# A change to a kernel

A Trainium2 kernel in raw Bass. Each change is traced through the code before it is run; then its result is given, and at the end why.

## The inputs

From the reference program:

~~~python
D_MODEL = 2048
BATCH = 1
SEQ = 256
DEPTH = 2
CHUNK = 64
N_A = max(1, DEPTH // 2)
N_B = DEPTH - N_A
EPS = 1e-6
PLE_DIM = 256
D_FF = 4 * D_MODEL
SSM_EXPAND = 2
D_INNER = SSM_EXPAND * D_MODEL
SSM_HEADDIM = 64
SSM_HEADS = D_INNER // SSM_HEADDIM
SSM_GROUPS = 8
SSM_STATE = 128
CONV_W = 4
GN = SSM_GROUPS * SSM_STATE
CONV_DIM = D_INNER + 2 * GN
IN_PROJ_DIM = D_INNER + CONV_DIM + SSM_HEADS
MLA_HEADS = 16
QK_NOPE = 128
QK_ROPE = 64
QK_HEAD = QK_NOPE + QK_ROPE
V_HEAD = 128
Q_LORA = 512
KV_LORA = 512
ROPE_THETA = 10000.0
Q_BLOCK = 128
kernel_name = 'yoco_mamba2_mla_hybrid'
~~~

The reference program's inputs, by name, type and shape:

~~~text
x: float32 [1, 256, 2048]
p: float32 [2, 1, 256, 256]
positions: int32 [1, 256]
ln_mix: float32 [2, 2048]
ln_mlp: float32 [2, 2048]
mlp_w1: float32 [2, 2048, 8192]
mlp_w2: float32 [2, 8192, 2048]
ple_norm: float32 [2, 2048]
ple_gate_w: float32 [2, 2048, 2048]
ple_proj_w: float32 [2, 256, 2048]
ssm_in_w: float32 [1, 2048, 10304]
ssm_conv_w: float32 [1, 4, 6144]
ssm_conv_b: float32 [1, 6144]
ssm_dt_bias: float32 [1, 64]
ssm_a_log: float32 [1, 64]
ssm_d: float32 [1, 64]
ssm_norm: float32 [1, 4096]
ssm_out_w: float32 [1, 4096, 2048]
kv_in_norm: float32 [2048]
w_dkv: float32 [2048, 512]
ckv_norm: float32 [512]
w_kr: float32 [2048, 64]
w_uk: float32 [512, 2048]
w_uv: float32 [512, 2048]
k_nope_norm: float32 [128]
k_rope_norm: float32 [64]
w_dq: float32 [1, 2048, 512]
cq_norm: float32 [1, 512]
w_uq: float32 [1, 512, 3072]
q_nope_norm: float32 [1, 128]
q_rope_norm: float32 [1, 64]
mla_out_w: float32 [1, 2048, 2048]
~~~

## The kernel

This version passes the check below. Parts that the changes do not touch are left out, as marked.

~~~python
import math
from contextlib import ExitStack, contextmanager
from itertools import chain
import numpy as np
import concourse.bass as bass
from concourse import mybir
F32, F32R, BF16, I32 = mybir.dt.float32, mybir.dt.float32r, mybir.dt.bfloat16, mybir.dt.int32
ALU, ACT, AX = mybir.AluOpType, mybir.ActivationFunctionType, mybir.AxisListType
P = 128
TOK, NT = 256, 2
D = 2048
KT = D // P
# ... lines 13 to 22 left out
MH, NOPE, ROPE, VH, LORA = 16, 128, 64, 128, 512
QH = NOPE + ROPE
HALF = ROPE // 2
QUADS, QUAD = 4, 4
# ... lines 27 to 44 left out
class Walk:
# ... lines 46 to 48 left out
    def at(self, name, k, div=1):
        step = self.per.get(name.rstrip("'"), 0) // div
        return k // div if self.i is None or not step else self.i * step + k // div
    def tick(self, name):
        k = self.k.get(name, 0)
        self.k[name] = k + 1
        return k
    def now(self, name, less=0):
        return self.at(name, self.k.get(name, 0) - less)
# ... lines 58 to 78 left out
def trunk_kernel(nc, x, p, positions, ln_mix, ln_mlp, mlp_w1, mlp_w2, ple_norm, ple_gate_w, ple_proj_w,
# ... lines 80 to 83 left out
    with ctx:
# ... lines 85 to 88 left out
        NH = NT * QUAD
        h = sb("h", [P, NT, D])
        xa_both = sb("xa", [P, KT, 2, TOK], F32R)
        xa = xa_both[:, :, 0], xa_both[:, :, 1]
        ya = sb("ya_hi", [P, KT, TOK], F32R), sb("ya_lo", [P, KT, TOK], F32R)
        raw = sb("raw", [P, RAW, 2, 512])
        w_hi, w_lo = sb("w_hi", [P, SPL, 2, 512], F32R), sb("w_lo", [P, SPL, 2, 512], F32R)
        pt = sb("pt_hi", [P, 2, TOK], F32R), sb("pt_lo", [P, 2, TOK], F32R)
# ... lines 97 to 102 left out
        cos, sin = sb("cos", [P, NT, HALF]), sb("sin", [P, NT, HALF])
        ssq, rstd = sb("ssq", [P, 6, NT, NB]), sb("rstd", [P, 6, NT])
        power, rstd_sq = sb("power", [P, 7, 16]), sb("rstd_sq", [P, 2, NT])
        r_sb, sq_sb, tmp = sb("r_sb", [P, NT, 512]), sb("sq_sb", [P, NT, 512]), sb("tmp", [P, 4, TOK])
# ... lines 107 to 110 left out
        at = [0]
        def part(*shape):
            n, a = math.prod(shape), at[0]
            at[0] += n
            assert at[0] <= SCRATCH, at
            v = scratch[:, a:a + n]
            if len(shape) == 2:
                return v.rearrange("p (a b) -> p a b", a=shape[0])
            if len(shape) == 3:
                return v.rearrange("p (a b c) -> p a b c", a=shape[0], b=shape[1])
            return v
        bct = part(2, GROUPS, TOK)
        late = at[0]
        dec_all = part(NT * GH * P)
        dec = [dec_all[:, b * GH * P:(b + 1) * GH * P].rearrange("p (h l) -> p h l", h=GH) for b in range(NT)]
        xdt = part(NT, GH, HDIM)
        sz = part(NT, 512)
        bg, cbo, cbd = part(2, TOK), part(P), part(NT, P)
        hqg, gng, gcv, ysum, yroot = part(10, GH), part(4), part(5, 4), part(NT), part(NT)
        xs_t = r_sb[:, :, :].rearrange("p t n -> p (t n)").rearrange("p (a b) -> p a b", a=4)
        y4 = sq_sb[:, :, :].rearrange("p t (h d) -> p t h d", h=GH)
        xw = tmp[:, 0:2, :].rearrange("p a b -> p (a b)").rearrange("p (a b) -> p a b", a=GH)
        carried = tmp[:, 2:4, :].rearrange("p a b -> p (a b)").rearrange("p (a b) -> p a b", a=GH)
        at[0] = 0
        vrows, pos_f, freq = part(4, P), part(NT), part(HALF)
        ang, turns = part(NT, HALF), part(NT, HALF)
        at[0] = late
        pad = [part(NT, HEADS) for _ in range(4)]
        at[0] = 0
        prj, p_sb = part(NT, D), part(NT, PLE)
        at[0] = 0
        qf, sqf = part(NT, QUAD * QH), part(NT, QUAD * QH)
        q8, sq8 = (v.rearrange("p t n -> p (t n)").rearrange("p (n d) -> p n d", d=QH) for v in (qf, sqf))
# ... lines 144 to 154 stand in the diff
        acc_a, acc_b = [ctx.enter_context(nc.psum_tensor(f"acc_{n}", [P, 2, 512], F32)) for n in "ab"]
        bank = [acc_a[:, 0], acc_a[:, 1], acc_b[:, 0], acc_b[:, 1]]
        acc = {"A": bank[0:2], "B": bank[2:4]}
        tp = ctx.enter_context(nc.psum_tensor("tp", [P, 4, TOK], F32))
        mid_both = ctx.enter_context(nc.psum_tensor("mid", [P, 2, 512], F32))
        mid = [mid_both[:, 0], mid_both[:, 1]]
        tflat = tp[:, :, :].rearrange("p a b -> p (a b)")
        ttok = tflat.rearrange("p (t n) -> p t n", t=NT)
        tbank = tflat[:, 0:512]
        halves = {"A": acc_a[:, :, :], "B": acc_b[:, :, :], "M": mid_both[:, :, :],
                  "T": tflat.rearrange("p (b n) -> p b n", b=2)}
        cs_t = sq_sb[0:HEADS, :, 0:P]
        cs_dram = nc.dram_tensor("cumulative", (NT, HEADS * P), F32, kind="Internal").ap()
        dt_t = sq_sb[0:HEADS, 0, 0:TOK]
# ... lines 169 to 171 left out
        mix_psum, rows_psum, dt_psum = bank[3], mid[0], mid[1][0:HEADS, 0:TOK]
        first_tmp = (tmp[:, :, :], k_t, q_t, tmp[:, :, :])
        s_raw = [sem(f"loaded{n}") for n in range(RAW)]
        s_x = [sem(f"x_in{n}") for n in range(NB)]
        S = {n: sem(n) for n in (
# ... lines 177 to 235 left out
            "kt",
            "csq",
            "crs",
            "cn",
# ... lines 240 to 245 stand in the diff
            "qrot",
            "Tq", "qt",
            "sc",
            "mx",
# ... lines 250 to 263 left out
        def _(sp):
            w = Walk(sp)
            def load(view, dst=lambda v: v):
                g = w.tick("G")
                if g >= RAW:
                    sp.wait_ge(S["lo"], w.at("G", g - RAW + 1))
# ... lines 270 to 331 left out
            def q_heads(i):
                for col, cols in ((0, 512), (512, Q2)):
                    for k in range(2):
                        load(uq[:, 2 * k:2 * k + 2, i * (QUAD * QH) + col:i * (QUAD * QH) + col + cols],
# ... lines 336 to 361 left out
        def _(pool):
            w = Walk(pool)
            def own(ins):
                ins.then_inc(S["po"], 1)
                w.tick("po")
                pool.wait_ge(S["po"], w.now("po"))
            values = (-0.5, EPS, 1.0 / D, 1.0 / LORA, 1.0 / NOPE, 1.0 / ROPE)
# ... lines 369 to 372 left out
            pool.memset(power[:, 6, 8:16], 1.0 / ROPE)
# ... lines 374 to 376 left out
            own(pool.memset(amask[:, :], 0.0))
            pool.affine_select(out=ident[:, :], in_=ident[:, :], compare_op=ALU.not_equal, fill=1.0,
                               base=0, pattern=[[-1, P]], channel_multiplier=1).then_inc(S["setup"], 1)
            pool.affine_select(out=identb[:, :], in_=identb[:, :], compare_op=ALU.not_equal, fill=1.0,
                               base=0, pattern=[[-1, P]], channel_multiplier=1)
            pool.affine_select(out=upper[:, :], in_=upper[:, :], compare_op=ALU.is_ge, fill=0.0,
# ... lines 383 to 388 left out
            def rows(column, vec):
# ... lines 390 to 393 left out
            rows(V_MLP, ln_mlp.rearrange("l (a b) -> (l a) b", b=P))
            rows(V_PLE, ple_norm.rearrange("l (a b) -> (l a) b", b=P))
            rows(V_KVIN, row128(kv_in_norm))
            rows(V_CKV, row128(ckv_norm))
            rows(V_CQ, row128(cq_norm[0]))
            rows(V_KN, row128(k_nope_norm))
            rows(V_QN, row128(q_nope_norm[0]))
            taps = ssm_conv_w[0].rearrange("k (a b) -> (k a) b", b=P)
            rows(V_CONV, taps[0:P])
            rows(V_CONV + P, taps[P:CONV_W * CONV_TILES])
            rows(V_CONV + CONV_W * CONV_TILES, row128(ssm_conv_b[0]))
            rows(V_SSM, row128(ssm_norm[0]))
            def root(src, n, dst):
                m = dst.shape[1]
                row = values.index(1.0 / n) if n else 6
                own(pool.tensor_tensor(dst, src, power[:, row, 0:m], ALU.mult))
                own(pool.tensor_tensor(dst, dst, power[:, 1, 0:m], ALU.add))
                return pool.tensor_tensor(dst, dst, power[:, 0, 0:m], ALU.pow)
            def stream_root(n):
                pool.wait_ge(S["sums"], (n + 1) * NB)
                s = ssq[:, n]
                own(pool.tensor_tensor(s[:, :, 0:2], s[:, :, 0:2], s[:, :, 2:4], ALU.add))
                own(pool.tensor_tensor(rstd[:, n], s[:, :, 0], s[:, :, 1], ALU.add))
                last = root(rstd[:, n], D, rstd[:, n])
                if n in (1, 4):
                    own(last)
# ... lines 420 to 426 left out
            with w.rounds(GROUPS, {"po": 2}) as i:
# ... lines 428 to 434 left out
                pool.tensor_copy(bg, bct[:, :, bass.ds(i, 1), :].rearrange("p a o t -> p (a o) t"))
                pool.tensor_copy(hqg, hq[:, :, bass.ds(i * GH, GH)])
                pool.tensor_copy(gng, vt[:, bass.ds(i * 4 + V_SSM, 4)]).then_inc(S["gp"], 1)
                pool.wait_ge(S["ys"], i + 1)
# ... lines 439 to 446 stand in the diff
            for t, (g, v) in zip(table, ((ga, cos), (gb, sin), (gb, cos), (ga, sin))):
                last = pool.tensor_tensor(t, v[:, :, :], g, ALU.mult)
            last.then_inc(S["rope_g"], 1)
            stream_root(3)
# ... lines 451 to 455 left out
            root(small[:, 4:6], ROPE, small[:, 10:12]).then_inc(S["crs"], 1)
# ... lines 457 to 469 left out
        def _(act):
            w = Walk(act)
            def split(cols=512):
                g = w.tick("G")
                act.wait_ge(s_raw[g % RAW], w.at("G", g, RAW) * 16 + 16)
                if g >= SPL:
                    act.wait_ge(S["used"], w.at("G", g - SPL + 1))
                act.activation(w_hi[:, g % SPL, :, 0:cols], raw[:, g % RAW, :, 0:cols], ACT.Copy)\
                    .then_inc(S["hi"], 1)
            def split_gained(col):
                g = w.tick("G")
                act.wait_ge(s_raw[g % RAW], w.at("G", g, RAW) * 16 + 16)
                act.wait_ge(S["used"], w.at("G", g - SPL + 1))
                for k in range(2):
                    last = act.activation(w_hi[:, g % SPL, k], raw[:, g % RAW, k], ACT.Copy,
# ... lines 485 to 495 left out
            def take(dst, pair, signal, func=ACT.Copy, n=None, late=0, root=None):
                def job(before):
                    act.wait_ge(S["used"], w.at("G", before + late))
# ... lines 499 to 501 left out
                    w.tick(signal)
                    last.then_inc(S[signal], 1)
                return job
            def act_hi(dst, src=None, event=None):
                def job(before=None):
                    name = event or "tm"
                    act.wait_ge(S[name], w.at(name, w.tick(name) + 1))
                    w.tick("ahi")
                    act.activation(dst, tmp[:, :, :] if src is None else src, ACT.Copy)\
                        .then_inc(S["ahi"], 1)
                return job
            def squares(src, dst, signal):
                if "junk" in w.busy:
                    name, k = w.busy["junk"]
                    act.wait_ge(S[name], w.at(name, k))
                w.busy["junk"] = signal, w.tick(signal) + 1
                for t in range(NT):
                    last = act.activation(junk[:, t, 0:src(t).free_size()], src(t), ACT.Square, accum_out=dst(t))
                last.then_inc(S[signal], 1)
            def sums(n, blk, event="hadd"):
                def job(before=None):
                    if event == "hadd":
                        act.wait_ge(S["hadd"], w.at("hadd", w.tick("hadd") + 1))
# ... lines 525 to 532 left out
            act.activation(junk[:, 0, 0:16], power[:, 0], ACT.Copy)
            def take_narrow(dst, pair, late=1):
                def job(before):
                    act.wait_ge(S["used"], before + late)
                    src = acc[pair][0][0:HEADS, 0:TOK] if pair else dt_psum
                    act.activation(dst, src, ACT.Copy).then_inc(S["nt"], 1)
                return job
            def rope_sines(before):
                act.wait_ge(S["rope_arg"], 1)
                act.activation(sin[:, :, :], ang, ACT.Sin)
                act.activation(cos[:, :, :], turns, ACT.Sin).then_inc(S["rope"], 1)
# ... lines 544 to 552 left out
            def rows_out(pair, after_x=False):
                rows = take(lambda t: r_sb[:, t], pair, "xr", n=0)
                def job(before):
                    if after_x:
                        act.wait_ge(S["Tb"], w.at("Tb", w.tick("Tb") + 1))
                    rows(before)
                return job
            def conv_first(taps):
                def job(before=None):
                    act.wait_ge(S["Tc"], w.at("Tc", w.tick("Tc") + 1))
                    if taps is gcv:
                        act.wait_ge(S["gc"], w.at("gc", w.tick("gc") + 1))
# ... lines 565 to 571 left out
            def conv_silu(dst):
                def job(before=None):
                    act.wait_ge(S["cv"], w.at("cv", w.tick("cv") + 1))
                    w.tick("si")
                    act.activation(dst, tmp[:, :, :], ACT.Silu).then_inc(S["si"], 1)
# ... lines 577 to 584 left out
            def decays(before=None):
                act.wait_ge(S["sg"], w.at("sg", w.tick("sg") + 1))
                w.tick("ex")
                act.activation(dec_all, dec_all, ACT.Exp, scale=-1.0).then_inc(S["ex"], 1)
            def cb_between(before=None):
                act.wait_ge(S["Tcb"], w.at("Tcb", w.tick("Tcb") + 1))
                w.tick("off")
                act.activation(cbo, tflat[:, P:2 * P], ACT.Copy).then_inc(S["off"], 1)
            def y_sums(before=None):
                act.wait_ge(S["yg"], w.at("yg", w.tick("yg") + 1))
# ... lines 595 to 632 left out
            unit({0: [y_sums], 2: [y_free, act_hi(tiles(ya, 0))],
                  7: [sums(1, 0), act_hi(tiles(xa, 0))]})
            def mlp(layer, pp, first):
                n = 1 + 3 * layer
                def middle(j):
                    def second_term(before):
                        act.wait_ge(S["used"], before)
                        for m, half in enumerate((pp[0] + "M", "T" + pp[1])[j % 2]):
                            w.tick("r")
                            act.activation(k_t[:, 2 * m:2 * m + 2], halves[half][:, :, TOK:2 * TOK], ACT.Copy)                                .then_inc(S["r"], 1)
# ... lines 643 to 653 left out
                for j in range(3):
                    jobs = {5: [sums(n + 1, j), act_hi(tiles(xa, j))]}
# ... lines 656 to 658 left out
            def gates(layer, pp):
# ... lines 660 to 662 left out
                def gate(j):
                    take_gate = take(lambda t: r_sb[:, t], pp[j % 2], "gs", ACT.Sigmoid, n)
                    def job(before):
                        if layer and j:
                            act.wait_ge(S["hadd"], w.at("hadd", w.tick("hadd") + 1))
# ... lines 668 to 673 left out
                jobs[3] = [sums(n, 3), act_hi(tiles(xa, 3))]
# ... lines 675 to 688 left out
            mlp(0, "BA", {1: [sums(1, 1), act_hi(tiles(xa, 1))], 3: [sums(1, 2), act_hi(tiles(xa, 2))],
                          5: [sums(1, 3), act_hi(tiles(xa, 3))]})
            gates(0, "BA")
            def take_c(dst, pair, col):
                def job(before):
# ... lines 694 to 697 left out
                    else:
                        act.wait_ge(S["Tn"], 2)
                        for t in range(NT):
                            last = act.activation(dst(t), tbank[:, t * ROPE:(t + 1) * ROPE], ACT.Copy,
# ... lines 702 to 706 left out
            unit({3: [take_c(lambda t: r_sb[:, t], "B", 0)], 7: [act_hi(tiles(xa, 0))]}, gains=V_KVIN)
# ... lines 708 to 723 left out
                squared(sqf, qf, 2 * i)
            def keys(i, chunks):
                take(lambda t: ktm[:, t], "A", "ev", late=chunks)(start)
            def k_squares(i):
# ... lines 728 to 733 stand in the diff
                act.activation(dst, tp[:, :, :], ACT.Copy, scale=gain).then_inc(S["qt"], 1)
            def q_copy():
                copied(q_t, vt[:, V_QN:V_QN + 1])
            def r_copy():
                copied(qr_t, 1.0)
# ... lines 739 to 749 left out
            def prob_copy():
                act.wait_ge(S["Tpt"], w.tick("Tpt") + 1)
                w.tick("ptc")
                act.activation(prob_t, tflat[:, 0:3 * P], ACT.Copy).then_inc(S["ptc"], 1)
            def out_hi(i, j):
                act_hi(ya[0][:, i * QUAD + j:i * QUAD + j + 1], tflat[:, 512:512 + TOK], "To")()
# ... lines 756 to 760 left out
            splits(1)
            take_c(lambda t: kr_tm[:, t], None, 4)(start)
            act_hi(tiles(xa, 1))()
            splits(1)
# ... lines 765 to 779 stand in the diff
            splits(2)
            k_copy()
            exps(0)
            splits(1)
            q_first(1, "A", 11)
# ... lines 785 to 796 left out
            prob_copy()
            keys(1, 15)
            out_hi(0, 2)
            splits(1)
            prob_copy()
# ... lines 802 to 807 stand in the diff
                    q_copy()
                    values(1, 17)
                    r_copy()
                    splits(2)
                    k_copy()
# ... lines 813 to 834 left out
                splits(1)
                k_squares(i + 1)
                splits(1)
                out_hi(i, 1)
                exps(3)
# ... lines 840 to 845 stand in the diff
                splits(1)
                out_hi(i, 3)
            splits(1)
            q_copy()
# ... lines 850 to 878 left out
            unit({4: [sums(4, 0), act_hi(tiles(xa, 0))], 6: [sums(4, 1), act_hi(tiles(xa, 1))]}, halves=7)
            mlp(1, "AB", {1: [sums(4, 2), act_hi(tiles(xa, 2))], 4: [sums(4, 3), act_hi(tiles(xa, 3))]})
            gates(1, "AB")
        @block.vector
        def _(dve):
            w = Walk(dve)
            def own(ins):
                ins.then_inc(S["dv"], 1)
                w.tick("dv")
                dve.wait_ge(S["dv"], w.now("dv"))
            def on(event, n=None):
                dve.wait_ge(S[event], w.at(event, w.tick(event) + 1))
            def signal(ins, event):
                w.tick(event)
                ins.then_inc(S[event], 1)
            def rest(cols=512):
                g = w.tick("G")
                dve.wait_ge(S["hi"], w.at("G", g + 1))
                dve.tensor_tensor(w_lo[:, g % SPL, :, 0:cols], raw[:, g % RAW, :, 0:cols],
                                  w_hi[:, g % SPL, :, 0:cols].bitcast(F32), ALU.subtract).then_inc(S["lo"], 1)
            def rest_gained(col):
                g = w.tick("G")
                dve.wait_ge(S["hi"], w.at("G", g + 1))
                for k in range(2):
                    last = dve.scalar_tensor_tensor(w_lo[:, g % SPL, k], raw[:, g % RAW, k], vt[:, col + k:col + k + 1],
                                                    w_hi[:, g % SPL, k].bitcast(F32), ALU.mult, ALU.subtract)
# ... lines 905 to 916 left out
            def lo(dst, src=None):
                def job(before=None):
                    on("ahi")
                    signal(dve.tensor_tensor(dst[1], tmp[:, :, :] if src is None else src,
                                             dst[0].bitcast(F32), ALU.subtract), "act")
                return job
            def gain(col, event="Th"):
                def job(before=None):
                    on(event)
                    g = gng if col is None else vt[:, col:col + 4]
                    signal(dve.tensor_tensor(tmp[:, :, :], tp[:, :, :],
                                             g.unsqueeze(2).to_broadcast([P, 4, TOK]), ALU.mult), "tm")
                return job
            def add_scaled(pair, blk, layer):
                def job(before):
                    dve.wait_ge(S["used"], w.at("G", before))
# ... lines 933 to 936 left out
                    signal(last, "hadd")
                return job
            def add(pair, blk, late=0):
                def job(before):
                    dve.wait_ge(S["used"], w.at("G", before + late))
# ... lines 942 to 944 left out
                    signal(last, "hadd")
                return job
            on("Tv")
# ... lines 948 to 1038 left out
            def exponents(before=None):
                dve.wait_ge(S["csb"], w.at("csb", w.tick("csb")) * (16 * NT) + 16 * NT)
# ... lines 1041 to 1109 left out
            def mlp(layer, pp, first):
                def middle(j):
                    def square(before):
                        for m, half in enumerate((pp[0] + "M", "T" + pp[1])[j % 2]):
                            on("r")
                            v = k_t[:, 2 * m:2 * m + 2]
                            signal(dve.tensor_tensor(v, halves[half][:, :, 0:TOK], v, ALU.add), "u")
                        dve.wait_ge(S["u"], w.now("u"))
                        signal(dve.scalar_tensor_tensor(q_t, k_t, 0.0, k_t, ALU.max, ALU.mult), "sq")
# ... lines 1119 to 1129 left out
                for j in range(3):
                    jobs = {3: [add_scaled(pp[j % 2], j, layer)], 5: [gain(V_PLE + 16 * layer + 4 * j)], 6: [lo(tiles(xa, j))]}
# ... lines 1132 to 1134 left out
            def gates(layer, pp):
                def gated(j):
                    def job(before):
                        on("gs")
                        if j == 0:
                            dve.wait_ge(S["pj"], 4 * layer + 4)
                        own(dve.tensor_tensor(r_sb[:, :, :], r_sb[:, :, :], prj[:, :, c512(512 * j)], ALU.mult))
                        v = h[:, :, c512(512 * j)]
                        signal(dve.tensor_tensor(v, v, r_sb[:, :, :], ALU.add), "hadd")
                    return job
                unit({3: [add_scaled(pp[1], 3, layer)]}, halves=4)
                unit({1: [gain(V_PLE + 16 * layer + 12)], 4: [lo(tiles(xa, 3))]})
# ... lines 1147 to 1157 left out
            mlp(0, "BA", {0: [lo(tiles(xa, 0))], 1: [add_out(2), gain(V_MLP + 4), add_out(3)], 2: [lo(tiles(xa, 1))],
                          3: [gain(V_MLP + 8)], 4: [lo(tiles(xa, 2))],
                          5: [gain(V_MLP + 12)], 6: [lo(tiles(xa, 3))]})
# ... lines 1161 to 1166 left out
            def normal_cq(before):
                normalised(r_sb, 6, 1).then_inc(S["cn"], 1)
            def gained_kr(before):
                g = before + 8
                dve.wait_ge(s_raw[g % RAW], w.at("G", g, RAW) * 16 + 16)
                v = narrow(raw[:, g % RAW])
                dve.tensor_tensor(v, v, vt[:, V_KVIN:V_KVIN + KT].unsqueeze(2).to_broadcast([P, KT, ROPE]),
                                  ALU.mult).then_inc(S["krw"], 1)
            unit({4: [normal_cq], 6: [gain(V_CQ)], 7: [lo(tiles(xa, 0)), gained_kr]}, gains=V_KVIN)
            start = w.k["G"]
            dve.wait_ge(S["rope"], 1)
            def rotate(dst, v, cs, sn, a, b):
                dve.tensor_tensor(a, v[0], cs, ALU.mult)
                own(dve.tensor_tensor(b, v[1], sn, ALU.mult))
                own(dve.tensor_tensor(dst[0], a, b, ALU.subtract))
                dve.tensor_tensor(a, v[1], cs, ALU.mult)
                own(dve.tensor_tensor(b, v[0], sn, ALU.mult))
                return dve.tensor_tensor(dst[1], a, b, ALU.add)
# ... lines 1185 to 1187 left out
            qrp4 = qrp.rearrange("p (t n) d -> p t n d", t=NT)
            spread = lambda v: v.unsqueeze(2).to_broadcast([P, NT, QUAD, HALF])
            def rests(n):
                for _ in range(n):
                    rest(Q2 if w.k["G"] - start in SHORT else 512)
            def q_sums():
                on("hs")
                dve.tensor_reduce(small[:, 24:32], sq8[:, :, NOPE:QH], AX.X, ALU.add)
                signal(dve.tensor_reduce(small[:, 16:24], sq8[:, :, 0:NOPE], AX.X, ALU.add), "st")
            def q_rotated():
# ... lines 1198 to 1200 left out
                dve.tensor_tensor(qrp4[:, :, :, HALF:ROPE], b, cb, ALU.mult)
                dve.tensor_tensor(b, b, sb_, ALU.mult)
                own(dve.tensor_tensor(a, a, sa, ALU.mult))
                dve.tensor_tensor(qrp4[:, :, :, 0:HALF], qrp4[:, :, :, 0:HALF], b, ALU.subtract)
                own(dve.tensor_tensor(qrp4[:, :, :, HALF:ROPE], qrp4[:, :, :, HALF:ROPE], a, ALU.add))
            def q_scaled():
                on("qrs")
                signal(dve.scalar_tensor_tensor(qn, qn, SCALE, small[:, 48:56].unsqueeze(2).to_broadcast([P, NH, NOPE]),
                                                ALU.mult, ALU.mult), "qn")
# ... lines 1210 to 1216 stand in the diff
                                         ksq.rearrange("p t (n d) -> p t n d", d=NOPE), AX.X, ALU.add), "st")
            def k_scaled():
                on("qrs")
                signal(dve.tensor_tensor(k8, k8, small[:, 64:72].unsqueeze(2).to_broadcast([P, NH, NOPE]),
                                         ALU.mult), "kn")
            def maxima(j):
                on("sc")
                b = STAT + 8 * (j % 2)
                dve.tensor_reduce(small[:, b + 2:b + 3], mid[j % 2][:, 0:P], AX.X, ALU.max, negate=True)
                signal(dve.tensor_reduce(small[:, b + 3:b + 4], mid[j % 2][:, P:3 * P], AX.X, ALU.max, negate=True), "mx")
            def probabilities(j):
                on("pe")
                b = STAT + 8 * (j % 2)
                own(dve.reciprocal(small[:, b + 6:b + 8], small[:, b + 4:b + 6]))
                v = prob[j % 2]
                dve.tensor_scalar(v[:, 0:P], v[:, 0:P], small[:, b + 6:b + 7], None, ALU.mult)
                signal(dve.tensor_scalar(v[:, P:3 * P], v[:, P:3 * P], small[:, b + 7:b + 8], None, ALU.mult), "pn")
            def out_lo(i, j):
                head = slice(i * QUAD + j, i * QUAD + j + 1)
                lo((ya[0][:, head], ya[1][:, head]), tflat[:, 512:512 + TOK].unsqueeze(1))()
            def out_add(pair, blk, chunks):
                add(pair, blk, chunks)(start)
            rests(3)
            normalised(sq_sb, 8, 2).then_inc(S["cn"], 1)
            rests(2)
            gain(V_CKV)()
            lo(tiles(xa, 1))()
            rests(1)
            own(normalised(kr_tm, 10, 3))
            own(dve.tensor_tensor(kr_tm, kr_tm, bc[:, 4].unsqueeze(1).to_broadcast([P, NT, ROPE]), ALU.mult))
# ... lines 1247 to 1254 stand in the diff
            rests(1)
# ... lines 1256 to 1261 stand in the diff
            maxima(0)
            probabilities(0)
            maxima(1)
            rests(1)
            probabilities(1)
            maxima(2)
            rests(1)
            probabilities(2)
            out_lo(0, 0)
            rests(1)
# ... lines 1272 to 1275 left out
            q_rotated()
            rests(1)
            out_lo(0, 2)
            q_scaled()
            rests(1)
# ... lines 1281 to 1286 stand in the diff
            rests(1)
            for i in (1, 2):
                if i == 2:
                    rests(2)
                maxima(0)
                rests(1)
                probabilities(0)
                maxima(1)
                rests(1)
                probabilities(1)
                maxima(2)
                rests(1)
# ... lines 1299 to 1301 left out
                rests(1)
                q_rotated()
                rests(1)
                maxima(3)
                q_scaled()
                rests(1)
                out_lo(i, 1)
# ... lines 1309 to 1314 stand in the diff
                rests(1)
                out_add("A", 2 * i - 2, 27 + 12 * (i - 1))
                rests(1)
                out_lo(i, 3)
                rests(1)
                out_add("B", 2 * i - 1, 29 + 12 * (i - 1))
            rests(3)
            maxima(0)
            probabilities(0)
            rests(1)
# ... lines 1325 to 1327 left out
            rests(2)
            maxima(2)
            probabilities(2)
            rests(1)
            out_lo(3, 0)
            rests(1)
            out_add("B", 1, 49)
            rests(1)
            maxima(3)
            probabilities(3)
            rests(1)
            out_lo(3, 1)
            rests(2)
            out_lo(3, 2)
            out_add("A", 2, 53)
            rests(2)
            out_lo(3, 3)
            unit({0: [lambda before: out_add("B", 3, 57)], 2: [lambda before: out_add("A", 0, 59)],
                  3: [gain(V_MLP + 16)], 4: [lo(tiles(xa, 0)), lambda before: out_add("B", 1, 61)],
                  5: [gain(V_MLP + 20)], 6: [lo(tiles(xa, 1)), lambda before: out_add("A", 2, 63)]}, halves=7)
            mlp(1, "AB", {0: [gain(V_MLP + 24)], 1: [lo(tiles(xa, 2)), lambda before: add("B", 3, 0)(before)],
                           4: [gain(V_MLP + 28)], 5: [lo(tiles(xa, 3))]})
            gates(1, "AB")
        @block.tensor
        def _(pe):
            w = Walk(pe)
            def hold(banks, event):
                for b in banks:
                    if b in w.busy:
                        name, k = w.busy[b]
                        pe.wait_ge(S[name], w.at(name, k))
# ... lines 1359 to 1361 left out
            def on(event):
                pe.wait_ge(S[event], w.at(event + "'", w.tick(event + "'") + 1))
            def half_chunk(x, tile, pair, first, last, cols=512):
                g = w.tick("G")
                pe.wait_ge(S["lo"], w.at("G", g + 1))
                for k in range(2):
                    for t in range(NT):
                        rows = slice(t * P, t * P + P)
                        dst = acc[pair][t][:, 0:cols]
                        xh, xl = x[0][:, tile + k, rows], x[1][:, tile + k, rows]
# ... lines 1372 to 1390 left out
            def turn_narrow(src, event):
                on("nt")
                hold("T", event)
                for t in range(NT):
                    last = pe.transpose(tbank[:, t * HEADS:(t + 1) * HEADS], src[:, t * P:t * P + P],
                                        ident[0:HEADS, 0:HEADS])
                last.then_inc(S["Tn"], 1)
            def unit(x, pair, event, jobs=None, need=None):
                hold(pair, event)
                for n in range(8):
                    if need and n % 2 == 0:
                        pe.wait_ge(S["act"], w.at("act", need[n // 2]))
# ... lines 1403 to 1405 left out
            def flip(src, per, n, m):
                for j in range(n):
                    for t in range(m):
                        last = pe.transpose(per(j, t), src(j, t), ident[:, :])
                return last
            def feature(j, t):
                return tp[:, j, t * P:t * P + P]
            def turn_h(blk, updates):
                def job():
# ... lines 1415 to 1417 left out
                    flip(lambda j, t: h[:, t, 512 * blk + P * j:512 * blk + P * j + P], feature, 4, NT)\
# ... lines 1419 to 1423 left out
            def turn_x(blk):
# ... lines 1425 to 1428 left out
                flip(src, dst, 4, NT).then_inc(S["Th"], 1)
# ... lines 1430 to 1451 left out
            def turn_rows():
                on("xr")
                hold("T", "cv")
                flip(lambda j, t: r_sb[:, t, P * j:P * j + P], feature, 4, NT).then_inc(S["Tc"], 1)
# ... lines 1456 to 1479 left out
            def turn_y():
                on("yn")
                hold("T", "act")
                flip(lambda j, t: sq_sb[:, t, P * j:P * j + P], feature, 4, NT).then_inc(S["Tyt"], 1)
# ... lines 1484 to 1514 left out
            def mlp(layer, pp, turns, posted):
                def up(j, jobs=None, need=None):
                    for n in range(8):
# ... lines 1518 to 1521 left out
                        for f in range(4):
# ... lines 1523 to 1526 left out
                            for k in range(2):
                                pe.matmul(dst, w_hi[:, g % SPL, k, P * f:P * f + P],
                                          xa_both[:, 2 * n + k].rearrange("p a t -> p (a t)"),
                                          start=n == 0 and k == 0, stop=False)
                        for f in range(4):
                            dst = halves[(pp[0] + "M", "T" + pp[1])[j % 2][f // 2]][:, f % 2]
                            for k in range(2):
                                mm = pe.matmul(dst[:, 0:TOK], w_lo[:, g % SPL, k, P * f:P * f + P],
                                               xa_both[:, 2 * n + k, 0], start=False, stop=n == 7 and k == 1)
# ... lines 1536 to 1538 left out
                def turn_p():
                    pe.wait_ge(S["pin"], 16 * (layer + 1))
                    hold("T", "act")
                    flip(lambda j, t: p_sb[:, t, P * j:P * j + P], feature, 2, NT).then_inc(S["Tp"], 1)
# ... lines 1543 to 1565 left out
                unit(xa, pp[0], "gs", None, [c - 3, c - 2, c, c + 1])
                for n in range(3):
                    unit(xa, pp[(n + 1) % 2], "gs", jobs(n, 3))
# ... lines 1569 to 1572 left out
            def turn_c(n):
                def job():
                    src = (r_sb, sq_sb)[n]
                    pe.wait_ge(S["cn"], n + 1)
                    hold("T", "act")
                    flip(lambda j, t: src[:, t, P * j:P * j + P], feature, 4, NT).then_inc(S["Th"], 1)
# ... lines 1579 to 1582 left out
            def q_heads():
                for pair, cols in (("A", 512), ("B", Q2)):
                    hold(pair, "ev")
                    for k in (0, 2):
                        yield from half_chunk(xa, k, pair, k == 0, k == 2, cols)
            def kv_heads():
                for pair in "AB":
                    hold(pair, "ev")
                    for k in (0, 2):
                        yield from half_chunk(xa, 4 + k, pair, k == 0, k == 2)
# ... lines 1593 to 1601 left out
            steps = chain(ready(act_heads - 1), q_heads(), ready(act_heads), kv_heads(),
                           q_heads(), kv_heads(), q_heads(), kv_heads(),
                           ready(act_heads + QUAD), out_rows(quad_rows[0], (0, 1)), q_heads(), kv_heads(),
                           out_rows(quad_rows[0], (2, 3)), ready(act_heads + 3 * QUAD),
                           out_rows(quad_rows[1], range(NB)))
            def fill(n):
                for _ in range(n):
                    next(steps)
            def turn_heads(src, event):
                on(event)
                hold("TU", "qt")
                flip(lambda j, t: src[:, t, j], feature, QUAD, NT).then_inc(S["Tq"], 1)
# ... lines 1614 to 1616 left out
            def turn_r():
                turn_heads(qrp.rearrange("p (t n) d -> p t n d", t=NT), "qrot")
            def turn_k():
                turn_heads(ktm.rearrange("p t (n d) -> p t n d", d=NOPE), "kn")
            def scores(i, j):
                if j >= 2:
                    pe.wait_ge(S["pe"], QUAD * i + j - 1)
                if j == 0:
                    pe.wait_ge(S["qt"], 3 * i + 3)
                    pe.wait_ge(S["krt"], 1)
                m = mid[j % 2]
                pe.matmul(m[:, 0:3 * P], identb[:, :], amask[:, :], start=True, stop=False)
# ... lines 1629 to 1635 stand in the diff
                hold("T", "ptc")
                for n in range(3):
                    last = pe.transpose(tflat[:, n * P:n * P + P], prob[j % 2][:, n * P:n * P + P], ident[:, :])
                last.then_inc(S["Tpt"], 1)
            def weigh(i, j):
# ... lines 1641 to 1644 left out
                v = [vtm[i % 2][:, t, j * VH:(j + 1) * VH] for t in range(NT)]
                o = tflat[:, 512:512 + TOK]
                pe.matmul(o, v[0], prob_t[:, 0:TOK], start=True, stop=False)
                pe.matmul(o[:, P:TOK], v[1], prob_t[:, TOK:3 * P], start=False, stop=True)\
                    .then_inc(S["To"], 1)
# ... lines 1650 to 1656 stand in the diff
                fill(next(plan))
                turn_r()
                fill(next(plan))
                turn_k()
                fill(next(plan))
                scores(i, 0)
                fill(next(plan))
                scores(i, 1)
                fill(next(plan))
                turn_probabilities(0)
                fill(next(plan))
                scores(i, 2)
                fill(next(plan))
                weigh(i, 0)
                fill(next(plan))
                turn_probabilities(1)
                fill(next(plan))
                scores(i, 3)
                fill(next(plan))
                weigh(i, 1)
                fill(next(plan))
                turn_probabilities(2)
                fill(next(plan))
                weigh(i, 2)
                fill(next(plan))
                turn_probabilities(3)
                fill(next(plan))
                weigh(i, 3)
                fill(next(plan))
            hold("B", "nt")
            narrow_chunk(ya, acc["B"][0][0:HEADS, 0:TOK])
            fill(2)
            turn_narrow(krow_t, "kt")
# ... lines 1690 to 1698 stand in the diff
            attend(3, (2, 2, 2, 2, 2, 2, 2, 2, 2, 2, 2, 2, 2, 2, 2))
            fill(3)
            w.busy["T"] = w.busy["U"]
            pe.wait_ge(S["act"], w.k["act"])
# ... lines 1703 to 1713 left out
def kernel(**inputs):
# ... lines 1715 to 1722 left out
    out = nc.dram_tensor("out_0", (1, TOK, D), F32, kind="ExternalOutput").ap()
# ... lines 1724 to 1726 left out
~~~

## The check

Each version is built for the chip and then run in the instruction-level simulator with its race detector on. The run must end, and the outputs must be finite and agree with the reference within bounds. A version can fail by a data race, a semaphore race, a deadlock, NaN or inf, wrong values, a read of memory that it has not written, or a refusal by the build. The simulator fills memory that was never written with NaN and refuses most reads of bytes that still belong to an earlier tile.

## Change 1, to the kernel above

~~~diff
--- before.py
+++ after.py
@@ -144,11 +144,12 @@
         ktm, vtm = part(NT, 512), [part(NT, 512), part(NT, 512)]
         k_t, q_t = (v[:, :, :].rearrange("p t n -> p (t n)").rearrange("p (a b) -> p a b", a=QUAD)
                     for v in (r_sb, sq_sb))
-        qr_t = tmp[:, :, :]
-        qrp, kr_t = part(NT * QUAD, P), part(TOK)
+        qr_t, kr_t = xa[0][:, 8:12], xa_both[:, 12]
+        qrp = part(NT * QUAD, P)
         prob = [part(3 * P), part(3 * P)]
         prob_t = part(3 * P)
-        kr_tm, krp = part(NT, ROPE), part(NT, P)
+        kr_tm = part(NT, ROPE)
+        krp = vtm[1][:, 0, :].rearrange("p (s t d) -> p s t d", s=2, t=NT)
         krow_t = prob_t[0:ROPE, 0:TOK]
         ksq = sqf[:, :, 0:512]
         table = [part(NT, HALF) for _ in range(4)]
@@ -240,6 +241,8 @@
             "rope_g",
             "Tkr",
             "krt",
+            "kv0", "kh",
+            "qv", "qh",
             "hs",
             "st", "qrs",
             "qn", "kn",
@@ -439,8 +442,6 @@
                 root(ysum, GW, yroot).then_inc(S["yr"], 1)
             for n in (1, 2):
                 stream_root(n)
-            pool.memset(krp, 0.0)
-            pool.memset(qrp, 0.0)
             pool.wait_ge(S["rope"], 1)
             pool.wait_ge(S["loads"], 16 * 6)
             ga, gb = (bc[:, 3, c:c + HALF].unsqueeze(1).to_broadcast([P, NT, HALF]) for c in (0, HALF))
@@ -728,6 +729,9 @@
                 squared(ksq, ktm[:, :, :], 2 * i + 1)
             def values(i, chunks):
                 take(lambda t: vtm[i % 2][:, t], "B", "ev", late=chunks)(start)
+            def r_hi():
+                act.wait_ge(S["qv"], w.at("qv", w.tick("qv") + 1))
+                act.activation(qrp[:, :, ROPE:P].bitcast(F32R), qrp[:, :, 0:ROPE], ACT.Copy).then_inc(S["qh"], 1)
             def copied(dst, gain):
                 act.wait_ge(S["Tq"], w.at("Tq", w.tick("Tq") + 1))
                 w.tick("qt")
@@ -765,15 +769,20 @@
             q_first(0, "A", 3)
             splits(2)
             q_second(0, "B", 5)
+            act.wait_ge(S["kv0"], 1)
+            for c in (0, ROPE):
+                last = act.activation(krp[:, 0, :, c:c + ROPE].bitcast(F32R), krp[:, 1, :, 0:ROPE], ACT.Copy)
+            last.then_inc(S["kh"], 1)
             splits(1)
             q_squares(0)
             act.wait_ge(S["Tkr"], 1)
-            act.activation(kr_t, tflat[:, 0:TOK], ACT.Copy).then_inc(S["krt"], 1)
+            act.activation(kr_t, tbank.rearrange("p (s t) -> p s t", s=2), ACT.Copy).then_inc(S["krt"], 1)
             splits(1)
             keys(0, 7)
             splits(1)
             k_squares(0)
             splits(1)
+            r_hi()
             q_copy()
             values(0, 9)
             r_copy()
@@ -802,6 +811,7 @@
             k_squares(1)
             splits(1)
             out_hi(0, 3)
+            r_hi()
             for i in (1, 2):
                 first = 17 + 12 * (i - 1)
                 if i == 1:
@@ -840,6 +850,7 @@
                 splits(1)
                 prob_copy()
                 values(i + 1, first + 8)
+                r_hi()
                 out_hi(i, 2)
                 splits(1)
                 prob_copy()
@@ -1210,7 +1221,11 @@
             def r_scaled():
                 v = qrp[:, :, 0:ROPE]
                 signal(dve.scalar_tensor_tensor(v, v, SCALE, small[:, 56:64].unsqueeze(2).to_broadcast([P, NH, ROPE]),
-                                                ALU.mult, ALU.mult), "qrot")
+                                                ALU.mult, ALU.mult), "qv")
+            def r_lo():
+                on("qh")
+                v = qrp[:, :, 0:ROPE]
+                signal(dve.tensor_tensor(v, v, qrp[:, :, ROPE:P], ALU.subtract), "qrot")
             def k_sums():
                 on("hs")
                 signal(dve.tensor_reduce(small[:, 32:40].rearrange("p (t n) -> p t n", t=NT),
@@ -1247,8 +1262,13 @@
             two = lambda v: (v[:, :, 0:HALF], v[:, :, HALF:ROPE])
             pad_a, pad_b = prob[0][:, 0:NT * HALF], prob[0][:, NT * HALF:2 * NT * HALF]
             pad_a, pad_b = (v.rearrange("p (a b) -> p a b", a=NT) for v in (pad_a, pad_b))
-            rotate(two(krp), two(kr_tm), cos[:, :, :], sin[:, :, :], pad_a, pad_b).then_inc(S["cn"], 1)
-            rests(3)
+            rotate(two(krp[:, 1]), two(kr_tm), cos[:, :, :], sin[:, :, :], pad_a, pad_b).then_inc(S["kv0"], 1)
+            rests(1)
+            dve.wait_ge(S["kh"], 1)
+            v = krp[:, 1, :, 0:ROPE]
+            own(dve.tensor_tensor(krp[:, 1, :, ROPE:P], v, krp[:, 0, :, 0:ROPE], ALU.subtract))
+            dve.tensor_tensor(v, v, krp[:, 0, :, 0:ROPE], ALU.subtract).then_inc(S["cn"], 1)
+            rests(2)
             q_sums()
             dve.wait_ge(S["rope_g"], 1)
             q_rotated()
@@ -1256,6 +1276,7 @@
             q_scaled()
             r_scaled()
             k_sums()
+            r_lo()
             rests(2)
             k_scaled()
             rests(2)
@@ -1281,6 +1302,7 @@
             out_lo(0, 3)
             r_scaled()
             k_sums()
+            r_lo()
             rests(1)
             k_scaled()
             rests(1)
@@ -1309,6 +1331,7 @@
                 probabilities(3)
                 r_scaled()
                 k_sums()
+                r_lo()
                 rests(1)
                 out_lo(i, 2)
                 k_scaled()
@@ -1629,7 +1652,8 @@
                 for t, (a, b) in enumerate(((0, P), (P, 3 * P))):
                     rows = slice(t * P, t * P + P)
                     pe.matmul(m[:, a:b], q_t[:, j, rows], k_t[:, j, 0:b - a], start=False, stop=False)
-                    last = pe.matmul(m[:, a:b], qr_t[:, j, rows], kr_t[:, 0:b - a], start=False, stop=t == 1)
+                    pe.matmul(m[:, a:b], qr_t[:, j, rows], kr_t[:, 0, 0:b - a], start=False, stop=False)
+                    last = pe.matmul(m[:, a:b], qr_t[:, j, rows], kr_t[:, 1, 0:b - a], start=False, stop=t == 1)
                 last.then_inc(S["sc"], 1)
             def turn_probabilities(j):
                 on("pn")
@@ -1650,7 +1674,8 @@
             def turn_kr():
                 pe.wait_ge(S["cn"], 3)
                 hold("T", "krt")
-                flip(lambda j, t: krp[:, t], lambda j, t: tflat[:, t * P:t * P + P], 1, NT).then_inc(S["Tkr"], 1)
+                flip(lambda j, t: krp[:, j, t], lambda j, t: tflat[:, j * TOK + t * P:j * TOK + t * P + P], 2, NT)\
+                    .then_inc(S["Tkr"], 1)
             def attend(i, plan):
                 plan = iter(plan)
                 turn_q()
@@ -1690,9 +1715,9 @@
             fill(1)
             turn_c(1)()
             w.busy["U"] = w.busy["T"]
-            fill(7)
+            fill(8)
             turn_kr()
-            fill(5)
+            fill(4)
             attend(0, (1, 2, 1, 1, 1, 1, 1, 1, 1, 1, 1, 1, 1, 1, 1))
             attend(1, (1, 2, 2, 1, 2, 1, 2, 1, 2, 1, 2, 1, 2, 2, 2))
             attend(2, (1, 2, 2, 1, 2, 1, 2, 1, 2, 1, 2, 1, 2, 2, 2))
~~~

### Trace

1. The hunks in order.
 - Allocation: `qr_t` moves from `tmp` to `xa[0][:, 8:12]`, and `kr_t` to `xa_both[:, 12]` ([P,2,256], F32R). `krp` becomes a view of `vtm[1][:, 0, :]`. `prob`, `kr_tm` and `table` shift in scratch.
 - Semaphores `kv0`, `kh`, `qv`, `qh` are added.
 - Pool loses the memsets of `krp` and `qrp`.
 - ACT gains `r_hi`, a `krp` high-part copy, a two-part `kr_t` copy, and three `r_hi()` sites.
 - DVE: `r_scaled` signals `qv`. `r_lo` is added at three sites, and `krp` gets two subtractions.
 - PE: two rope matmuls per block, `turn_kr` does 4 transposes, and the fills go from 7/5 to 8/4.

2. Arithmetic. `krp[:,0]` becomes [kh, kh] and `krp[:,1]` becomes [k-kh, k-kh]. `qrp` becomes [q-qh, qh]. Contracting over 128 rows, part 0 gives (ql+qh)·kh and part 1 gives (ql+qh)·kl, so the sum is q·k. The same high/low scheme serves the weights. The first subtraction on `krp[:,1]` reads v and is followed by `own`, then v is overwritten, so the order is right.

3. Do the removed memsets leave unwritten bytes? `krp[:,1]` columns 0:64 come from `rotate` and 64:128 from the first subtraction. `krp[:,0]` gets both halves from the loop `for c in (0, ROPE)`. `qrp` 0:64 comes from `q_rotated`, 64:128 from `r_hi`. All 128 columns are written before the transposes.

4. Shapes and banks. `vtm[1][:,0,:]` holds 512 = 2·2·128. `turn_kr` writes `tflat` 0..511, one 2 KiB bank. It holds T, and `w.busy["U"]` covers the other bank. `tbank` splits as 2×256 into `kr_t` [P,2,256]. Both rope operands are F32R. Only the last matmul with t==1 carries stop, as before.

5. Scratch aliasing. `qf` and `sqf` take 3072 words, `ktm` ends at 4096, `vtm[0]` at 5120, `vtm[1]` at 6144, `qrp` at 7168, `prob_t` at 8320, `kr_tm` at 8448, and `table` at 8704. `prj` and `p_sb` end at 4608, below `vtm[1]`. The table now lies over `bg` (8192..8704), used in the group rounds. Pool writes the table only after `stream_root(1)` and `(2)`, whose sums follow the mixer's output. The first values into `vtm[1]` come from `values(1, 17)`, and ACT has by then waited `Tkr`, which covers the transposes' reads.

6. Is `xa` free in tiles 8 to 12? `q_heads` reads tiles 0..3 and `kv_heads` 4..7. The narrow chunk reads `ya`. Tiles 8..15 are next written in `mlp(1)` jobs, each behind `tm`, behind a PE transpose issued after all scores. The Trainium skill states that matmuls complete in program order, so the reads are over. Between heads, `r_copy` waits on `Tq` of `turn_r(i+1)`, after `scores(i, 3)`.

7. How fine is a fill? The fills sum to 2+1+8+4+16+24+24+30+3 = 112. The late counts put 56 chunks after the narrow one (up to 57), so two fills make a chunk.

8. Could `kv0`/`kh` deadlock at the start? DVE does 3+2+1 = 6 rests before `kv0`. ACT needs six splits before its wait. The count is partly left out, but the old `act_hi(tiles(xa, 1))` waits on `tm` from `gain(V_CKV)`, which follows 5 rests, so at least 5 splits precede it. Then come 1 and 2 more, giving 8. That covers the six and the seventh rest before `wait_ge(S["kh"], 1)`.

9. PE before `turn_kr`: 11 fills now, the eleventh opening chunk index 6, which needs lo = 7. DVE issues that seventh rest before it waits on `kh`. The `used` count at that point is 6, the same as with the old 10 fills, so ACT's split credit is not reduced.

10. First `r_hi`. DVE has 6+1+2+1 = 10 rests before `r_scaled`. ACT has at least 8+4 = 12 splits before `r_hi`, and `k_squares(0)` comes earlier, so `k_sums` gets its `hs`. PE waits in `turn_r` for `qrot`, with used = 9 after 16 fills. Before the change the following fill was already held behind `q_copy`, which sits after the same splits. No cycle forms.

11. Second site. ACT order is `out_hi(0, 3)`, then `r_hi`, then `q_copy`. DVE order is `out_lo(0, 3)`, `r_scaled`, `k_sums`, `r_lo`. `r_hi` needs only `qv`, and `out_lo(0, 3)` needs `ahi` issued ahead of it. `k_squares(1)` also comes ahead. `turn_q` holds the U bank behind that `out_lo`, as far as the printed holds show.

12. Loop site, i=1. `r_hi` stands behind `values(2, 25)`, so PE must reach used 25 while DVE may sit in `r_lo`. Fills before attend(1) are 31. The plan sums to 17 through `weigh(1, 1)`, giving 48 = 24 chunks plus the narrow one: 25, before `turn_probabilities(2)`. DVE rests before this `r_lo`: 10, 12, 14, 17, 18, 19, 20, 22 at loop entry, then 6 more = 28. 28 covers 25.

13. i=2: DVE adds 4, then 2, then 6, giving 40 against 37. Fills are 55+17 = 72, used 37. `probabilities(3)` needs `exps(3)`, which ACT issues before `r_hi`. ACT's `prob_copy` needs `probabilities(2)`, earlier on DVE. `out_hi(i, 2)` after `r_hi` waits on `weigh(i, 2)`, which `r_lo` does not need. Part of the ACT split count is left out. The old `out_hi(i, 2)` relied on `out_lo(i, 1)` after those rests, and no split lies between it and `r_hi`.

14. Counts: `qv`, `qh` and `qrot` each rise 1+1+2 = 4 times, matching four `turn_r`. Each has one incrementing engine. `cn` still reaches 3. Overwrite of `qrp` 64:128 by the next `r_hi`: ACT has passed the previous `Tq`, so PE's read is done. `r_lo` reads v after `qh`, which implies `r_scaled` finished.

15. Weighing: no fault certain on any schedule was found. The riskiest new access is DVE's blocking `on("qh")` in the loop. It is closed by `r_hi` needing only used 25/37, against 28/40 rests already issued. The remaining doubt lies in unseen split counts. The forecast is that the version passes.

Verdict before the run: it passes the check (chance of passing: 85 in 100).

### Result

The version passed the check. It also gave the right result on a Trainium2 chip.

## Why change 1 passed

A near version deadlocked:

~~~text
DeadlockException: Deadlock detected!
simulate(): machine quiescent with 30 timeline(s) still parked — deadlock:
  core 0 I-1073: parked on SemWait { wait: SyncWait { sync_type: semaphore, id: 113, ant_name: Some("lo"), wait_mode: sem_ge_imm, wait_value: Some(543), wait_reg: None }, receive_overhead_ns: 0 }
  core 0 I-14621: parked on SemWait { wait: SyncWait { sync_type: semaphore, id: 181, ant_name: Some("cn"), wait_mode: sem_ge_imm, wait_value: Some(3), wait_reg: None }, receive_overhead_ns: 12 }
  core 0 I-1961: parked on SemWait { wait: SyncWait { sync_type: semaphore, id: 190, ant_name: Some("st"), wait_mode: sem_ge_imm, wait_value: Some(2), wait_reg: None }, receive_overhead_ns: 35 }
[cut]
~~~

From that version to this one:

~~~diff
--- before.py
+++ after.py
@@ -770,10 +770,10 @@
             splits(2)
             q_second(0, "B", 5)
-            splits(1)
-            q_squares(0)
             act.wait_ge(S["kv0"], 1)
             for c in (0, ROPE):
                 last = act.activation(krp[:, 0, :, c:c + ROPE].bitcast(F32R), krp[:, 1, :, 0:ROPE], ACT.Copy)
             last.then_inc(S["kh"], 1)
+            splits(1)
+            q_squares(0)
             act.wait_ge(S["Tkr"], 1)
             act.activation(kr_t, tbank.rearrange("p (s t) -> p s t", s=2), ACT.Copy).then_inc(S["krt"], 1)
@@ -1264,5 +1264,10 @@
             pad_a, pad_b = (v.rearrange("p (a b) -> p a b", a=NT) for v in (pad_a, pad_b))
             rotate(two(krp[:, 1]), two(kr_tm), cos[:, :, :], sin[:, :, :], pad_a, pad_b).then_inc(S["kv0"], 1)
-            rests(3)
+            rests(1)
+            dve.wait_ge(S["kh"], 1)
+            v = krp[:, 1, :, 0:ROPE]
+            own(dve.tensor_tensor(krp[:, 1, :, ROPE:P], v, krp[:, 0, :, 0:ROPE], ALU.subtract))
+            dve.tensor_tensor(v, v, krp[:, 0, :, 0:ROPE], ALU.subtract).then_inc(S["cn"], 1)
+            rests(2)
             q_sums()
             dve.wait_ge(S["rope_g"], 1)
@@ -1711,7 +1716,7 @@
             turn_c(1)()
             w.busy["U"] = w.busy["T"]
-            fill(7)
+            fill(8)
             turn_kr()
-            fill(5)
+            fill(4)
             attend(0, (1, 2, 1, 1, 1, 1, 1, 1, 1, 1, 1, 1, 1, 1, 1))
             attend(1, (1, 2, 2, 1, 2, 1, 2, 1, 2, 1, 2, 1, 2, 2, 2))
~~~

The place most easily broken is the handoff of the rope key. PE stands at `pe.wait_ge(S["cn"], 3)` in `turn_kr`. Two increments come from `normalised(r_sb, 6, 1)` and `normalised(sq_sb, 8, 2)`. The third must follow the split of `krp`. This version rotates into `krp[:, 1]` and signals `kv0`. ACT copies the high part and signals `kh`. DVE waits on `kh`, makes both subtractions, and the last carries `.then_inc(S["cn"], 1)`.

The near version, as its diff prints it, signals only `kv0` after `rotate` and goes straight to `rests(3)` and `q_sums()`. The printed code holds no third increment of `cn`. The message shows this directly: I-14621 is parked on `cn` at 3. Without `Tkr`, ACT stops before `k_squares(0)`, so DVE's `k_sums` gets no second `hs` and `st` never reaches 2; the parked waiter at 2 (I-1961) is likely Pool. The wait on `lo` for 543 is likely a follower too.

The rule, from code and message, is that a threshold needs increments that add up to it. ACT's copy stands before `splits(1)`, and at least 8 splits cover the seventh rest, so the new wait on `kh` closes no cycle. Whether the near version's ACT order or fills would fail alone was not run.

The trace in hindsight. The forecast was right. Step 8 decided the `kv0`/`kh` handoff, and step 14 recorded that `cn` still reaches 3, the count the near version misses. Recounted: 112 fills, `lo` 7 at the eleventh fill, at least 12 splits before the first `r_hi`, rests 28 against 25 and 40 against 37, scratch ends 6144 and 8704. Step 15 ranks the loop's `on("qh")` as riskiest, while the near failure sat at `cn`. Steps 8, 11, 12 and 13 touch left-out splits, holds or rests; the first and the last two use lower bounds from printed lines. The pass settles the doubt over unseen split counts in the simulator, and the separate chip run gave the right result.

To carry over. When a producer that signalled a counted semaphore is split into stages with new semaphores, recount the increments of the old one against its consumer's threshold. Then check that the engine in the middle reaches its stage on work already issued.
